# A change to a kernel

A Trainium2 kernel in Tile. Each change is traced through the code before it is run; then its result is given, and at the end why.

## The reference

~~~python
import math
import jax, jax.numpy as jnp
from jax import lax
import numpy as np
D_MODEL = 1024
BATCH = 1
SEQ = 1024
DEPTH = 2
N_MIXERS = 2
N_HEADS = 8
QK_HEAD_DIM = 128
V_HEAD_DIM = 128
KV_RANK = 256
IDX_HEADS = 8
IDX_HEAD_DIM = 64
TOPK_MAX = 256
Q_BLOCK = 128
A_IN = N_HEADS * QK_HEAD_DIM + KV_RANK + IDX_HEADS * IDX_HEAD_DIM + IDX_HEAD_DIM + IDX_HEADS
GMLP_HALF = 2 * D_MODEL
GMLP_GROUPS = 8
GMLP_GROUP_DIM = GMLP_HALF // GMLP_GROUPS
CHUNK = 128
D_FF = -(-8 * D_MODEL // (3 * 256)) * 256
N_MOD = 6
EPS = 1e-6
N_A = (DEPTH + 1) // 2
N_B = DEPTH // 2
kernel_name = 'hybrid_dsa_gmlp_swiglu_adaln'
def rmsnorm(x, g):
    xf = x.astype(jnp.float32)
    y = xf * lax.rsqrt(jnp.mean(xf * xf, axis=-1, keepdims=True) + EPS)
    return (y * g.astype(jnp.float32)).astype(x.dtype)
def layernorm(x, g, b):
    xf = x.astype(jnp.float32)
    mu = jnp.mean(xf, axis=-1, keepdims=True)
    xc = xf - mu
    var = jnp.mean(xc * xc, axis=-1, keepdims=True)
    return (xc * lax.rsqrt(var + EPS) * g.astype(jnp.float32) + b.astype(jnp.float32)).astype(x.dtype)
def modulate(h, shift, scale):
    return h * (1 + scale[:, None, :]) + shift[:, None, :]
def dsa_mixer(h, w_in, g_kv, g_kidx, b_kidx, w_uk, w_uv, w_o):
    B, T, _ = h.shape
    proj = h @ w_in
    o1 = N_HEADS * QK_HEAD_DIM
    o2 = o1 + KV_RANK
    o3 = o2 + IDX_HEADS * IDX_HEAD_DIM
    o4 = o3 + IDX_HEAD_DIM
    q = proj[..., :o1].reshape(B, T, N_HEADS, QK_HEAD_DIM)
    c_kv = rmsnorm(proj[..., o1:o2], g_kv)
    q_idx = proj[..., o2:o3].reshape(B, T, IDX_HEADS, IDX_HEAD_DIM)
    k_idx = layernorm(proj[..., o3:o4], g_kidx, b_kidx)
    w_idx = proj[..., o4:] * (IDX_HEADS ** -0.5 * IDX_HEAD_DIM ** -0.5)
    q_lat = jnp.einsum('bthd,hdr->bthr', q, w_uk) * (QK_HEAD_DIM ** -0.5)
    top_k = min(TOPK_MAX, T // 4)
    nb = T // Q_BLOCK
    key_pos = jnp.arange(T)
    def to_blocks(a):
        return a.reshape(B, nb, Q_BLOCK, *a.shape[2:]).swapaxes(0, 1)
    def block(args):
        qi_b, wi_b, ql_b, start = args
        q_pos = start + jnp.arange(Q_BLOCK)
        causal = key_pos[None, :] <= q_pos[:, None]
        logits = jnp.einsum('bqhd,bsd->bqhs', qi_b, k_idx).astype(jnp.float32)
        score = jnp.einsum('bqhs,bqh->bqs', jax.nn.relu(logits), wi_b.astype(jnp.float32))
        score = jnp.where(causal[None], score, -jnp.inf)
        _, idx = lax.top_k(score, top_k)
        valid = idx <= q_pos[None, :, None]
        c_sel = jax.vmap(lambda cb, ib: cb[ib])(c_kv, idx)
        att = jnp.einsum('bqhr,bqkr->bqhk', ql_b, c_sel).astype(jnp.float32)
        att = jnp.where(valid[:, :, None, :], att, -jnp.inf)
        p = jax.nn.softmax(att, axis=-1).astype(c_sel.dtype)
        return jnp.einsum('bqhk,bqkr->bqhr', p, c_sel)
    starts = jnp.arange(nb, dtype=jnp.int32) * Q_BLOCK
    o_lat = lax.map(block, (to_blocks(q_idx), to_blocks(w_idx), to_blocks(q_lat), starts))
    o_lat = o_lat.swapaxes(0, 1).reshape(B, T, N_HEADS, KV_RANK)
    o = jnp.einsum('bthr,hrd->bthd', o_lat, w_uv).reshape(B, T, N_HEADS * V_HEAD_DIM)
    return o @ w_o
def gmlp_mixer(h, w_in, ln_g, ln_b, w_s, b_s, w_out):
    B, T, _ = h.shape
    z = jax.nn.gelu(h @ w_in, approximate=False)
    u = z[..., :GMLP_HALF]
    v = layernorm(z[..., GMLP_HALF:], ln_g, ln_b)
    nc = T // CHUNK
    v = v.reshape(B, nc, CHUNK, GMLP_GROUPS, GMLP_GROUP_DIM)
    w_causal = w_s * jnp.tril(jnp.ones((CHUNK, CHUNK), dtype=w_s.dtype))
    mixed = jnp.einsum('gts,bcsge->bctge', w_causal, v) + b_s.T[:, :, None]
    y = u * mixed.reshape(B, T, GMLP_HALF)
    return y @ w_out
def swiglu(h, w_gate, w_up, w_down):
    return (jax.nn.silu(h @ w_gate) * (h @ w_up)) @ w_down
def setup_inputs(seed: int = 0) -> dict:
    key = jax.random.key(seed)
    ks = jax.random.split(key, 24)
    f32 = jnp.float32
    nrm = lambda k, shape, s: jax.random.normal(k, shape, f32) * s
    D = D_MODEL
    return {
        'x': nrm(ks[0], (BATCH, SEQ, D), 1.0),
        'c': nrm(ks[1], (BATCH, D), 1.0),
        'mod_w': nrm(ks[2], (DEPTH, D, N_MOD * D), 0.5 * D ** -0.5),
        'mod_b': nrm(ks[3], (DEPTH, N_MOD * D), 0.02),
        'norm_mix_g': 1.0 + nrm(ks[4], (DEPTH, D), 0.02),
        'norm_ffn_g': 1.0 + nrm(ks[5], (DEPTH, D), 0.02),
        'a_w_in': nrm(ks[6], (N_A, D, A_IN), D ** -0.5),
        'a_g_kv': 1.0 + nrm(ks[7], (N_A, KV_RANK), 0.02),
        'a_g_kidx': 1.0 + nrm(ks[8], (N_A, IDX_HEAD_DIM), 0.02),
        'a_b_kidx': nrm(ks[9], (N_A, IDX_HEAD_DIM), 0.02),
        'a_w_uk': nrm(ks[10], (N_A, N_HEADS, QK_HEAD_DIM, KV_RANK), QK_HEAD_DIM ** -0.5),
        'a_w_uv': nrm(ks[11], (N_A, N_HEADS, KV_RANK, V_HEAD_DIM), KV_RANK ** -0.5),
        'a_w_o': nrm(ks[12], (N_A, N_HEADS * V_HEAD_DIM, D), (N_HEADS * V_HEAD_DIM) ** -0.5),
        'b_w_in': nrm(ks[13], (N_B, D, 2 * GMLP_HALF), D ** -0.5),
        'b_ln_g': 1.0 + nrm(ks[14], (N_B, GMLP_HALF), 0.02),
        'b_ln_b': nrm(ks[15], (N_B, GMLP_HALF), 0.02),
        'b_w_s': nrm(ks[16], (N_B, GMLP_GROUPS, CHUNK, CHUNK), 0.5 * CHUNK ** -0.5),
        'b_b_s': 1.0 + nrm(ks[17], (N_B, GMLP_GROUPS, CHUNK), 0.1),
        'b_w_out': nrm(ks[18], (N_B, GMLP_HALF, D), GMLP_HALF ** -0.5),
        'ffn_w_gate': nrm(ks[19], (DEPTH, D, D_FF), D ** -0.5),
        'ffn_w_up': nrm(ks[20], (DEPTH, D, D_FF), D ** -0.5),
        'ffn_w_down': nrm(ks[21], (DEPTH, D_FF, D), D_FF ** -0.5),
        'final_g': 1.0 + nrm(ks[22], (D,), 0.02),
    }
def reference(x, c, mod_w, mod_b, norm_mix_g, norm_ffn_g, a_w_in, a_g_kv, a_g_kidx, a_b_kidx,
              a_w_uk, a_w_uv, a_w_o, b_w_in, b_ln_g, b_ln_b, b_w_s, b_b_s, b_w_out,
              ffn_w_gate, ffn_w_up, ffn_w_down, final_g):
    c_act = jax.nn.silu(c)
    for layer in range(DEPTH):
        mod = c_act @ mod_w[layer] + mod_b[layer]
        sh1, sc1, g1, sh2, sc2, g2 = jnp.split(mod, N_MOD, axis=-1)
        h = modulate(rmsnorm(x, norm_mix_g[layer]), sh1, sc1)
        j = layer // N_MIXERS
        if layer % N_MIXERS == 0:
            y = dsa_mixer(h, a_w_in[j], a_g_kv[j], a_g_kidx[j], a_b_kidx[j],
                          a_w_uk[j], a_w_uv[j], a_w_o[j])
        else:
            y = gmlp_mixer(h, b_w_in[j], b_ln_g[j], b_ln_b[j], b_w_s[j], b_b_s[j], b_w_out[j])
        x = x + g1[:, None, :] * y
        h = modulate(rmsnorm(x, norm_ffn_g[layer]), sh2, sc2)
        x = x + g2[:, None, :] * swiglu(h, ffn_w_gate[layer], ffn_w_up[layer], ffn_w_down[layer])
    return rmsnorm(x, final_g)
_drawn_inputs = setup_inputs
def setup_inputs(seed=0):
    import zlib
    import numpy as np
    out = dict(_drawn_inputs(seed))
    spreads = {}
    factors = {'norm_mix_g': 6.774,
     'norm_ffn_g': 6.822,
     'a_g_kv': 8.0,
     'a_g_kidx': 8.0,
     'a_b_kidx': 8.0,
     'b_ln_g': 47.854,
     'b_ln_b': 47.556,
     'final_g': 8.227,
     'b_b_s': 3.395}
    for name, (base, spread) in spreads.items():
        noise = np.random.default_rng([zlib.crc32(name.encode()), seed]).standard_normal(out[name].shape)
        drawn = base * np.exp(spread * noise) if base else spread * noise
        out[name] = __import__('jax').numpy.asarray(drawn.astype(out[name].dtype))
    for name, factor in factors.items():
        out[name] = (out[name] * factor).astype(out[name].dtype)
    return out
~~~

## The kernel

This version passes the check below. Parts that the changes do not touch are left out, as marked.

~~~python
from contextlib import ExitStack
import concourse.bass as bass
import concourse.tile as tile
from concourse import mybir
from concourse.masks import make_identity
from concourse._compat import with_exitstack
F32 = mybir.dt.float32
F32R = mybir.dt.float32r
BF16 = mybir.dt.bfloat16
I32 = mybir.dt.int32
I16 = mybir.dt.int16
AF = mybir.ActivationFunctionType
ALU = mybir.AluOpType
PSUM = bass.MemoryType.PSUM
DRAM = bass.MemoryType.DRAM
P = 128
D = 1024
T = 1024
KT = 8
CW = 512
NH = 8
NB = 8
TOPK = 256
FT = 22
GE = 16
EPS = 1e-6
NEG = -3.0e38
ATT_SCALE = 128 ** -0.5
IDX_SCALE = (8 ** -0.5) * (64 ** -0.5)
VSTEP = (1, 2)
SKEW = 4
SK1 = 3
SK0 = 2
V_MODB, V_NMIX, V_NFFN, V_FIN, V_GKV, V_LNG, V_LNB, V_N = 0, 96, 112, 128, 136, 138, 154, 170
@with_exitstack
def trunk(ctx, tc, xT, c, modT, vec, kgb, w_idx, w_a, wuk, wuv, wo, wg, wu, wd,
          bwu, bwv, bwo, bws, bbs, outT):
    nc = tc.nc
    PE, DVE, ACT, POOL, SP = nc.tensor, nc.vector, nc.scalar, nc.gpsimd, nc.sync
    cst = ctx.enter_context(tc.tile_pool(name="cst", bufs=1))
    pg = ctx.enter_context(tc.tile_pool(name="pg", bufs=37))
    wrp = ctx.enter_context(tc.tile_pool(name="wrp", bufs=2))
    wsp = ctx.enter_context(tc.tile_pool(name="wsp", bufs=8))
    tmp = ctx.enter_context(tc.tile_pool(name="tmp", bufs=4))
    sm = ctx.enter_context(tc.tile_pool(name="sm", bufs=4))
    psa = ctx.enter_context(tc.tile_pool(name="psa", bufs=4, space=PSUM))
    psb = ctx.enter_context(tc.tile_pool(name="psb", bufs=4, space=PSUM))
    drm = ctx.enter_context(tc.tile_pool(name="drm", bufs=1, space=DRAM))
    def page(name, dt=F32):
        return pg.tile([P, 1024], dt, name=name, tag="pg")
    def t2(name, dt=F32):
        return tmp.tile([P, CW], dt, name=name, tag="t2")
    def pa(name):
        return psa.tile([P, CW], F32, name=name, tag="pa")
    def pb(name):
        return psb.tile([P, CW], F32, name=name, tag="pb")
    def hl(name):
        t = pg.tile([P, 2, CW], F32R, name=name, tag="pg")
        return t[:, 0, :], t[:, 1, :]
    def f(ap):
        return ap.bitcast(F32)
    def split_w(src, n, name, pool=None, eng=None, rpool=None):
        pl_, tag = pool or (wsp, "ws")
        rp, rtag = rpool or (wrp, "wr")
        r = rp.tile([P, 1024], F32, name=name + "r", tag=rtag)
        SP.dma_start(r[:, :n], src)
        h = pl_.tile([P, 1024], F32R, name=name + "h", tag=tag)
        l = pl_.tile([P, 1024], F32R, name=name + "l", tag=tag)
        ACT.copy(h[:, :n], r[:, :n])
        (eng or DVE).tensor_sub(l[:, :n], r[:, :n], f(h[:, :n]))
        return h, l
    def kslices(hl, n, w=P):
        h, l = hl
        return [(h[:, k * w:(k + 1) * w], l[:, k * w:(k + 1) * w]) for k in range(n)]
    def mm3(ps, st, mv, first, last):
        sh, sl = st
        mh, ml = mv
        PE.matmul(ps, sh, mh, start=first, stop=False)
        PE.matmul(ps, sh, ml, start=False, stop=False)
        PE.matmul(ps, sl, mh, start=False, stop=last)
    def acc_mm(ps, sts, mvs):
        n = len(sts)
        for i in range(n):
            mm3(ps, sts[i], mvs[i], i == 0, i == n - 1)
    def evac(ps, hi, lo):
        ACT.copy(hi, ps)
        DVE.tensor_sub(lo, ps, f(hi))
    SUM_ENG = {1: POOL, 2: POOL, 5: DVE, 6: POOL, 7: POOL}
    LO_ENG = {1: DVE, 2: DVE, 3: DVE, 4: POOL, 5: DVE, 6: DVE, 7: POOL}
    UA_ENG = POOL
    ident = cst.tile([P, P], F32, name="ident")
    make_identity(nc, ident)
    ones = cst.tile([P, P], F32, name="ones")
    DVE.memset(ones, 1.0)
    V = cst.tile([P, V_N], F32, name="V")
# ... lines 96 to 100 left out
    modv = [cst.tile([P, 48], F32, name=f"modv{l}") for l in range(2)]
    asc = [[cst.tile([P, KT], F32, name=f"asc{l}{s}") for s in range(2)] for l in range(2)]
    def mod_dot(l, j, m=None):
        if m is None:
            m = wrp.tile([P, 1024], F32, name="md", tag="wr")
        SP.dma_start(m, modT[l, j])
        dot = sm.tile([P, 1], F32, name="dot")
        DVE.scalar_tensor_tensor(m, m, 1.0, cact, op0=ALU.mult, op1=ALU.mult, accum_out=dot)
        DVE.tensor_add(modv[l][:, j:j + 1], dot, V[:, V_MODB + 48 * l + j:V_MODB + 48 * l + j + 1])
    def mod_a(l, s, k):
        gcol = (V_NFFN if s else V_NMIX) + 8 * l + k
        j = 24 * s + 8 + k
        DVE.scalar_tensor_tensor(asc[l][s][:, k:k + 1], modv[l][:, j:j + 1], 1.0, V[:, gcol:gcol + 1],
                                 op0=ALU.add, op1=ALU.mult)
    def rsqrt_small(v, n):
        s = sm.tile([P, 8], F32, name="rs_s")
        ACT.activation(s[:, :n], v, AF.Sqrt)
        y0 = sm.tile([P, 8], F32, name="rs_y0")
        DVE.reciprocal(y0[:, :n], s[:, :n])
        t = sm.tile([P, 8], F32, name="rs_t")
        DVE.tensor_mul(t[:, :n], y0[:, :n], y0[:, :n])
        DVE.scalar_tensor_tensor(t[:, :n], t[:, :n], -0.5, v, op0=ALU.mult, op1=ALU.mult)
        y = sm.tile([P, 8], F32, name="rs_y")
        DVE.scalar_tensor_tensor(y[:, :n], t[:, :n], 1.5, y0[:, :n], op0=ALU.add, op1=ALU.mult)
        return y
    def rstd_bcast(xs, n_feat, acc=None, sqs=None, mid=None):
# ... lines 127 to 136 left out
        v = sm.tile([P, 8], F32, name="var")
# ... lines 138 to 143 left out
        dg = t2("dg")
        DVE.tensor_mul(dg.rearrange("p (b t) -> p b t", b=4), ident[:, None, :].to_broadcast([P, 4, P]),
                       y[:, :4, None].to_broadcast([P, 4, P]))
        rb = pb("rb")
        PE.matmul(rb, ones, dg, start=True, stop=True)
        return rb
    def norm_k(x, rb, a, sh, k):
        xr = t2("xr")
        DVE.tensor_mul(xr, x, rb)
        h = t2("hf")
        ACT.activation(h, xr, AF.Identity, scale=a[:, k:k + 1], bias=sh[:, k:k + 1])
        hi, lo = hl("h")
        ACT.copy(hi, h)
        (POOL if k % 2 else DVE).tensor_sub(lo, h, f(hi))
        return hi, lo
    def norm_chunk(xp, ch, a, sh):
        cs = slice(ch * CW, ch * CW + CW)
        rb = rstd_bcast([x[:, cs] for x in xp], D)
        return [norm_k(xp[k][:, cs], rb, a, sh, k) for k in range(KT)]
    x0 = [page("x0") for _ in range(KT)]
    for ch in range(2):
# ... lines 165 to 169 left out
    for ch in range(2):
        cs = slice(ch * CW, ch * CW + CW)
        ACT.copy(rbs[:, cs], rstd_bcast([x[:, cs] for x in x0], D, acc0[:, cs], [t[:, cs] for t in sq0]))
    def mod_first(k):
        mod_dot(0, 8 + k, page("md"))
        mod_dot(0, k, page("md"))
        mod_a(0, 0, k)
# ... lines 177 to 180 left out
    kwp = [psa.tile([P, CW], F32, name="kw_ps", tag="pa") for _ in range(2)]
# ... lines 182 to 185 left out
    def q_in(hlk, ch):
        return [t[:, Q0:] for t in hlk] if ch == 0 else hlk
    for k in range(KT):
        for ch in range(2):
# ... lines 190 to 193 left out
        for ch in range(2):
            mm3(kwp[ch][:72], wis[k], h0[ch][k], k == 0, k == KT - 1)
        for (i, ch), p in qip.items():
# ... lines 197 to 199 left out
    for ch in range(2):
# ... lines 201 to 203 left out
    def q_slot(h, ch):
        if ch == 0:
            return qiA[h // 4][:, (h % 4) * 256:(h % 4 + 1) * 256]
        return qiB[h // 2][:, (h % 2) * CW:(h % 2 + 1) * CW]
    def q_out(i, ch, p):
        n = CW if ch else CW - Q0
        q0, q1 = q_slot(2 * i, ch), q_slot(2 * i + 1, ch)
        ACT.copy(q0[0:64], p[0:64, :n])
        DVE.tensor_sub(q0[64:128], p[0:64, :n], f(q0[0:64]))
        ACT.copy(q1[64:128], p[64:128, :n])
        DVE.tensor_sub(q1[0:64], p[64:128, :n], f(q1[64:128]))
    for (i, ch), p in qip.items():
# ... lines 216 to 223 left out
    for ch in range(2):
# ... lines 225 to 228 left out
    gb = cst.tile([P, 2, 64], F32, name="gb")
    SP.dma_start(gb, kgb.to_broadcast([P, 128]).rearrange("p (a d) -> p a d", a=2))
    mv = cst.tile([P, NB, 2], F32, name="mv")
    for b in range(NB):
        st6 = sm.tile([P, 6], F32, name="st6")
        DVE.bn_stats(st6, kn[:, b, 0:64])
        DVE.bn_aggr(mv[:, b, :], st6)
    kv_ = sm.tile([P, NB], F32, name="kvar")
# ... lines 237 to 246 left out
    aw = cst.tile([P, NB, 8], F32, name="aw")
    sg = cst.tile([P, NB, 8], F32, name="sg")
# ... lines 249 to 252 left out
    for ch in range(2):
# ... lines 254 to 257 left out
    ckv = [(page("ch", F32R), page("cl", F32R)) for _ in range(2)]
    def ckv_chunk(ch):
        cs = slice(ch * CW, ch * CW + CW)
        craw = page("cr").rearrange("p (a t) -> p a t", a=2)
        for i in range(2):
            p = pb("c_ps")
            acc_mm(p, wc[i], h0[ch])
            ACT.copy(craw[:, i, :], p)
        rb = rstd_bcast([craw[:, i, :] for i in range(2)], 256)
        for i in range(2):
            cr = craw[:, i, :]
            DVE.scalar_tensor_tensor(cr, cr, V[:, V_GKV + i:V_GKV + i + 1], rb, op0=ALU.mult, op1=ALU.mult)
            ACT.copy(ckv[i][0][:, cs], cr)
            POOL.tensor_sub(ckv[i][1][:, cs], cr, f(ckv[i][0][:, cs]))
    ckv_chunk(0)
    blocks = list(range(2, NB))
    ng = len(blocks)
    groups = ((0, 1), (2, 3), (4, 5))
    sc, bias = {}, {}
    p24 = page("sc")
    sc[2], sc[4] = p24[:, :384], p24[:, 384:1024]
    for qb in (3, 5):
        sc[qb] = page("sc")[:, :(qb + 1) * P]
    for qb in (6, 7):
        sc[qb] = wsp.tile([P, 1024], F32, name="scw", tag="ws")[:, :(qb + 1) * P]
    for qbs in ((3, 2, 1, 0), (5, 4), (7, 6)):
        t = pg.tile([P, 2048], BF16, name="bias", tag="pg")
        o = 0
        for qb in qbs:
            bias[qb] = t[:, o:o + (qb + 1) * P]
            o += (qb + 1) * P
    for qb in range(2):
        n = (qb + 1) * P
        POOL.memset(bias[qb], 0.0)
        dgn = bias[qb][:, qb * P:n]
        POOL.affine_select(out=dgn, in_=dgn, compare_op=ALU.is_ge, fill=NEG, base=0,
                           pattern=[[-1, P]], channel_multiplier=1)
    def idx_scores(qb):
        n = (qb + 1) * P
        s_ = sc[qb]
        for s0 in range(0, n, CW):
            w = min(CW, n - s0)
            for h in range(8):
                p = pa("lg_ps")
                c0 = (qb - 4) * P if qb >= 4 else (qb - 2) * P
                q = q_slot(h, qb // 4)[:, c0:c0 + P]
                PE.matmul(p[:, :w], q, kiH[:, s0:s0 + w], start=True, stop=False)
                PE.matmul(p[:, :w], q, kiL[:, s0:s0 + w], start=False, stop=True)
                r = p
                ACT.activation(r[:, :w], p[:, :w], AF.Relu, scale=aw[:, qb, h:h + 1])
                if h == 0:
                    DVE.tensor_scalar(s_[:, s0:s0 + w], r[:, :w], sg[:, qb, 0:1], None, op0=ALU.mult)
                else:
                    DVE.scalar_tensor_tensor(s_[:, s0:s0 + w], r[:, :w], sg[:, qb, h:h + 1], s_[:, s0:s0 + w],
                                             op0=ALU.mult, op1=ALU.add)
        dgn = s_[:, qb * P:n]
        POOL.affine_select(out=dgn, in_=dgn, compare_op=ALU.is_ge, fill=NEG, base=0,
                           pattern=[[-1, P]], channel_multiplier=1)
    er = pg.tile([P, 2, 1024], BF16, name="er", tag="pg")
    cnt = cst.tile([P, ng], F32, name="cnt")
    sgn = cst.tile([P, ng], F32, name="sgn")
    nth = cst.tile([P, ng], F32, name="nth")
    cand = cst.tile([P, ng], I32, name="cand")
    rej = cst.tile([P, ng], I32, name="rej")
    need = cst.tile([P, ng], F32, name="need")
    lim = cst.tile([P, ng], F32, name="lim")
    for i, qb in enumerate(blocks):
        POOL.memset(lim[:, i:i + 1], float(2 * TOPK - (qb + 1) * P))
    def count_ge(i, th):
        DVE.tensor_scalar(bias[blocks[i]], sc[blocks[i]], th, None, op0=ALU.is_ge, op1=ALU.add,
                          accum_out=cnt[:, i:i + 1])
    def topk_high(g):
        gs = slice(g[0], g[-1] + 1)
        for i in g:
            count_ge(i, 0.0)
        DVE.tensor_scalar(cand[:, gs], cnt[:, gs], float(TOPK), -1.0, op0=ALU.is_lt, op1=ALU.mult)
        DVE.tensor_scalar(cand[:, gs], cand[:, gs], 1 << 30, None, op0=ALU.bitwise_xor)
        for bit in range(30, 15, -1):
            DVE.tensor_scalar(nth[:, gs], f(cand[:, gs]), -0.999999, -2.0 ** -125, op0=ALU.mult, op1=ALU.add)
            for i in g:
                hw = sc[blocks[i]].bitcast(BF16).rearrange("p (n u) -> p n u", u=2)[:, :, 1]
                ACT.activation(bias[blocks[i]], hw, AF.Sign, bias=nth[:, i:i + 1], scale=1.0,
                               accum_out=sgn[:, i:i + 1])
            DVE.tensor_tensor(rej[:, gs], sgn[:, gs], lim[:, gs], op=ALU.is_lt)
            DVE.tensor_scalar(rej[:, gs], rej[:, gs], float(1 << bit), None, op0=ALU.mult)
            DVE.scalar_tensor_tensor(cand[:, gs], rej[:, gs], 1 << (bit - 1), cand[:, gs],
                                     op0=ALU.bitwise_xor, op1=ALU.bitwise_xor)
    def topk_low(g):
        gs = slice(g[0], g[-1] + 1)
        for bit in range(15, -1, -1):
            for i in g:
                count_ge(i, f(cand[:, i:i + 1]))
            DVE.tensor_scalar(rej[:, gs], cnt[:, gs], float(TOPK), float(1 << bit), op0=ALU.is_lt, op1=ALU.mult)
            DVE.scalar_tensor_tensor(cand[:, gs], rej[:, gs], (1 << bit) >> 1, cand[:, gs],
                                     op0=ALU.bitwise_xor, op1=ALU.bitwise_xor)
        for i in g:
            qb = blocks[i]
            n = (qb + 1) * P
            th = f(cand[:, i:i + 1])
            e, rk = er[:, 0, :n], er[:, 1, :n].bitcast(I16)
            DVE.tensor_scalar(bias[qb], sc[qb], th, None, op0=ALU.is_gt, op1=ALU.add, accum_out=cnt[:, i:i + 1])
            DVE.tensor_scalar(need[:, i:i + 1], cnt[:, i:i + 1], -1.0, float(TOPK), op0=ALU.mult, op1=ALU.add)
            DVE.tensor_scalar(e, sc[qb], th, None, op0=ALU.is_equal)
            DVE.tensor_tensor_scan(rk, e, e, 0.0, op0=ALU.add, op1=ALU.bypass)
            DVE.scalar_tensor_tensor(e, rk, need[:, i:i + 1], e, op0=ALU.is_le, op1=ALU.mult)
            DVE.scalar_tensor_tensor(bias[qb], bias[qb], -1.0, e, op0=ALU.add, op1=ALU.add)
            ACT.activation(bias[qb], bias[qb], AF.Copy, scale=-NEG)
    q_d = drm.tile([NH, P, T], F32, name="q_d")
    o_d = drm.tile([NH, P, CW], F32, name="o_d")
    WQ = {}
    def q_load(h):
        if h < NH:
            WQ[h] = kslices(split_w(w_a[h], 1024, "wq", eng=POOL), KT)
    def q_proj(h):
        w = WQ[h]
        q = wsp.tile([P, 1024], F32, name="qT", tag="ws")
        for ch in range(2):
            p = pb("q_ps")
            acc_mm(p, w, h0[ch])
            ACT.copy(q[:, ch * CW:(ch + 1) * CW], p)
        SP.dma_start(q_d[h], q)
        q_load(h + 1)
    mod_q = [(0, j) for j in range(16, 48)] + [(1, j) for j in range(48)]
    def filler(n=3, pages=False):
        for _ in range(n):
            if mod_q:
                mod_dot(*mod_q.pop(0), page("md") if pages else None)
    q_load(0)
    for i in groups[0]:
        idx_scores(blocks[i])
    for i in groups[2]:
        idx_scores(blocks[i])
    ckv_chunk(1)
    for h in range(0, 1):
        q_proj(h)
    for i in groups[1]:
        idx_scores(blocks[i])
    for h in range(1, 8):
        q_proj(h)
    topk_high(groups[0])
    topk_high(groups[2])
    topk_low(groups[0])
    topk_high(groups[1])
    topk_low(groups[2])
    topk_low(groups[1])
    def split_pg(src, n, name):
        r = wrp.tile([P, 1024], F32, name=name + "r", tag="wr")
        SP.dma_start(r[:, :n], src)
        h, l = hl(name)
        ACT.copy(h[:, :n], r[:, :n])
        POOL.tensor_sub(l[:, :n], r[:, :n], f(h[:, :n]))
        return h, l
    K = [[None] * NH for _ in range(2)]
    VV = [[None] * 4 for _ in range(2)]
    def prep(h, ch):
        cs = slice(ch * CW, ch * CW + CW)
        hp = h // 2
        wk = kslices(split_pg(wuk[h], 256, "wk"), 2)
        K[ch][h] = kh, kl = hl("k")
        p = pa("k_ps")
        acc_mm(p, wk, [(a[:, cs], b[:, cs]) for a, b in ckv])
        evac(p, kh, kl)
        if h % 2 == 0:
            wv = kslices(split_pg(wuv[hp], 512, "wv"), 2, 256)
            VV[ch][hp] = vh, vl = page("vh", F32R), page("vl", F32R)
            for b2 in range(2):
                p = pa("v_ps")
                for s in range(2):
                    b = 4 * ch + 2 * b2 + s
                    acc_mm(p[:, s * 256:(s + 1) * 256],
                           [(hh[:, b * P:(b + 1) * P], ll[:, b * P:(b + 1) * P]) for hh, ll in ckv], wv)
                evac(p, vh[:, b2 * CW:(b2 + 1) * CW], vl[:, b2 * CW:(b2 + 1) * CW])
        q = t2("q")
        SP.dma_start(q, q_d[h, :, cs])
        qh, ql = hl("q")
        ACT.copy(qh, q)
        POOL.tensor_sub(ql, q, f(qh))
        return qh, ql
    def scores(h, ch, q, Sp):
        qh, ql = q
        for qs in range(4):
            qb = 4 * ch + qs
            n = (qb + 1) * P
            if n > CW or qs in (0, 3):
                S = wsp.tile([P, 1024], F32, name="S", tag="ws")
                off = 0
            else:
                off = qs * (qs + 1) // 2 * P
            S_ = S[:, off:off + n]
            Sp.append(S_)
            nm = sm.tile([P, 4], F32, name="nm")
            for ci, s0 in enumerate(range(0, n, CW)):
                w_ = min(CW, n - s0)
                kh, kl = K[ci][h]
                p = pa("s_ps")
                mm3(p[:, :w_], (qh[:, qs * P:(qs + 1) * P], ql[:, qs * P:(qs + 1) * P]),
                    (kh[:, :w_], kl[:, :w_]), True, True)
                DVE.tensor_tensor_reduce(S_[:, s0:s0 + w_], p[:, :w_], bias[qb][:, s0:s0 + w_], 1.0,
                                         (nm[:, 0:1] if ci else NEG), ALU.add, ALU.max,
                                         accum_out=nm[:, ci:ci + 1])
                lastc = ci
            DVE.tensor_scalar(nm[:, 2:3], nm[:, lastc:lastc + 1], -ATT_SCALE, None, op0=ALU.mult)
            den = sm.tile([P, 2], F32, name="den")
            ACT.activation(S_, S_, AF.Exp, bias=nm[:, 2:3], scale=ATT_SCALE, accum_out=den[:, 0:1])
            DVE.reciprocal(den[:, 1:2], den[:, 0:1])
            ACT.activation(S_, S_, AF.Copy, scale=den[:, 1:2])
            yield
    oB = []
    def values(h, ch, Sp):
        nsb = 4 * (ch + 1)
        po = pa("o_ps")
        for sb in range(nsb):
            q0 = max(0, sb - 4 * ch)
            p = pb("pt_ps")
            for qs in range(q0, 4):
                PE.transpose(p[:, qs * P:(qs + 1) * P], Sp[qs][:, sb * P:(sb + 1) * P], ident)
            c0 = q0 * P
            ph, pl = hl("pT")
            ACT.copy(ph[:, c0:], p[:, c0:])
            DVE.tensor_sub(pl[:, c0:], p[:, c0:], f(ph[:, c0:]))
            vo = (sb % 4) * 256 + (h % 2) * P
            vh, vl = VV[sb // 4][h // 2]
            mm3(po[:, c0:], (vh[:, vo:vo + P], vl[:, vo:vo + P]),
                (ph[:, c0:], pl[:, c0:]), sb == 0, sb == nsb - 1)
            yield
        if ch:
            oh, ol = hl("o")
            evac(po, oh, ol)
            oB.append((oh, ol))
        else:
            o = t2("o")
            ACT.copy(o, po)
            SP.dma_start(o_d[h], o)
    units = [(h, ch) for ch in range(2) for h in range(NH)]
    qs_ = {0: prep(*units[0])}
    Sps = {}
    def steps(g, n):
        for _ in range(n):
            next(g, None)
    for u in range(len(units) + 1):
        if u + 1 < len(units):
            qs_[u + 1] = prep(*units[u + 1])
        sg_ = vg_ = None
        if u < len(units):
            Sps[u] = []
            sg_ = scores(*units[u], qs_.pop(u), Sps[u])
        if u:
            vg_ = values(*units[u - 1], Sps.pop(u - 1))
        for _ in range(5):
            if vg_ is not None:
                steps(vg_, VSTEP[units[u - 1][1]])
            if sg_ is not None:
                steps(sg_, 1)
        if vg_ is not None:
            steps(vg_, 10)
        if u < len(units) and units[u][1]:
            filler(3)
    for k in range(KT):
        mod_a(0, 1, k)
    x1 = [page("x1") for _ in range(KT)]
    def residual(ps, xk, ch, gate, src=None):
        cs = slice(ch * CW, ch * CW + CW)
        DVE.scalar_tensor_tensor(xk[:, cs], ps, gate, (xk[:, cs] if src is None else src), op0=ALU.mult, op1=ALU.add)
    g_d = drm.tile([FT, P, T], F32, name="g_d")
    def mv_new():
        return {j: [] for j in range(1, 8)}
    def part(raw, op, other, eng, eng2):
        hi, lo = hl("mv")
        if op is None:
            s = raw
        else:
            s = t2("ms")
            eng.tensor_tensor(s, raw, other, op=op)
        ACT.copy(hi, s)
        eng2.tensor_sub(lo, s, f(hi))
        return hi, lo
    def norm_raw(x, rb, a, sh, k, h):
        xr = t2("xr")
        DVE.tensor_mul(xr, x, rb)
        ACT.activation(h, xr, AF.Identity, scale=a[:, k:k + 1], bias=sh[:, k:k + 1])
    def moving(xp, ch, a, sh, B, mid=None):
        cs = slice(ch * CW, ch * CW + CW)
        rb = rstd_bcast([x[:, cs] for x in xp], D, mid=mid)
# ... lines 541 to 560 left out
    x_d = [drm.tile([KT, P, T], F32, name="x_d") for _ in range(2)]
    def x_save(x, ch):
        cs = slice(ch * CW, ch * CW + CW)
        for k in range(KT):
            SP.dma_start(x_d[0][k, :, cs], x[k][:, cs])
    def ffn(l, x, B, pieces, filler):
        H = CW
        def load(i):
            r = []
            for src in (wg, wu):
                t = wrp.tile([P, 1024], F32, name="wgu", tag="wr")
                SP.dma_start(t, src[l, i])
                r += [t[:, :H], t[:, H:]]
            return r
        def combo(r, j, i):
# ... lines 576 to 578 left out
            t = wsp.tile([P, 2, H], F32R, name="wst", tag="ws")
            if o[1] is None:
                s = o[0]
            else:
                s = tmp.tile([P, H], F32, name="wsum", tag="wt", bufs=2)
# ... lines 584 to 587 left out
        def prod(ps, r, j, i):
            w = r[j] if isinstance(r, dict) else combo(r, j, i)
            for k in range(4):
                sh, sl = w[k]
                mh, ml = B[j][k]
                PE.matmul(ps, sh, mh, start=k == 0, stop=False)
                PE.matmul(ps, sh, ml, start=False, stop=False)
                PE.matmul(ps, sl, mh, start=False, stop=k == 3)
        def early(i, r, X):
            p4, p2 = pa("p4"), pa("p2")
            prod(p4, r, 4, i)
            ACT.copy(X[:, :CW], p4)
            prod(p2, r, 2, i)
            ACT.copy(X[:, CW:], p2)
            return X
        def late(i, r, X):
# ... lines 604 to 607 left out
            if X is None:
                X = early(i, r, page("uv"))
            Y = page("gu")
# ... lines 611 to 634 left out
        def pre(i):
            r = load(i)
            es[i] = {4: combo(r, 4, i), 2: combo(r, 2, i)}
# ... lines 638 to 651 left out
        def get(pi, i, ch):
            r = t2("ga")
            SP.dma_start(r, g_d[starts[pi] + i, :, ch * CW:(ch + 1) * CW])
            hi, lo = hl("act")
            ACT.copy(hi, r)
            (POOL if i % 2 else DVE).tensor_sub(lo, r, f(hi))
            return hi, lo
        act = {}
        todo = [(pi, i, ch) for pi, nf in enumerate(pieces) for ch in range(2) for i in range(nf)]
        def fetch(n):
            for _ in range(n):
                if todo:
                    k = todo.pop(0)
                    act[k] = get(*k)
# ... lines 666 to 683 left out
    PIECES = [6, 6, 5, 5]
    M0 = mv_new()
    for ch in range(2):
        if ch == 0:
            os_ = []
            for h in range(NH):
                o = t2("o")
                SP.dma_start(o, o_d[h])
                oh, ol = hl("o")
                ACT.copy(oh, o)
                POOL.tensor_sub(ol, o, f(oh))
                os_.append((oh, ol))
        else:
            os_ = oB
# ... lines 698 to 704 left out
        if ch:
# ... lines 706 to 710 left out
    for ch in F0:
# ... lines 712 to 718 left out
    z_d = drm.tile([NB, P, 2 * D], F32, name="z_d")
    st = cst.tile([P, NB, 4, 6], F32, name="zst")
# ... lines 721 to 733 left out
    zmv = cst.tile([P, NB, 2], F32, name="zmv")
    for b in range(NB):
        DVE.bn_aggr(zmv[:, b, :], st[:, b].rearrange("p a s -> p (a s)"))
    zv = sm.tile([P, NB], F32, name="zvar")
    DVE.tensor_scalar(zv, zmv[:, :, 1], EPS, None, op0=ALU.add)
    zr_ = rsqrt_small(zv, NB)
    zr = cst.tile([P, NB], F32, name="zr")
    DVE.tensor_copy(zr, zr_)
    M1 = mv_new()
    for g in range(8):
        ws3 = pg.tile([P, 8, P], F32, name="ws3", tag="pg")
        wc = sm.tile([P, 2, P], F32R, name="wc", bufs=2)
        SP.dma_start(ws3[:, 0, :], bws[:, g * P:(g + 1) * P])
        POOL.affine_select(out=ws3[:, 0, :], in_=ws3[:, 0, :], compare_op=ALU.is_ge, fill=0.0, base=0,
                           pattern=[[1, P]], channel_multiplier=-1)
# ... lines 749 to 811 left out
    for ch in F1:
        cs = slice(ch * CW, ch * CW + CW)
        rb = rstd_bcast([x[:, cs] for x in x1], D)
# ... lines 815 to 818 left out
def _layout(i):
    import numpy as np
    def ca(a):
        return np.ascontiguousarray(a)
    def wt(w, width=128):
        k, m = w.shape
        return ca(w.reshape(k // 128, 128, m // width, width).transpose(2, 1, 0, 3)).reshape(m // width, 128, -1)
    def cols(v):
        return np.reshape(v, (-1, 128)).T
# ... lines 828 to 855 left out
def kernel(**inputs):
# ... lines 857 to 861 left out
    args = [nc.dram_tensor(n, a.shape, mybir.dt.from_np(a.dtype), kind="ExternalInput").ap()
            for n, a in arrays.items()]
    args.append(nc.dram_tensor("outT", (8, 128, 1024), F32, kind="ExternalOutput").ap())
    with tile.TileContext(nc) as tc:
# ... lines 866 to 870 left out
~~~

## The check

Each version is built for the chip and then run in the instruction-level simulator with its race detector on. The run must end, and the outputs must be finite and agree with the reference within bounds. A version can fail by a data race, a semaphore race, a deadlock, NaN or inf, wrong values, a read of memory that it has not written, or a refusal by the build. The simulator fills memory that was never written with NaN and refuses most reads of bytes that still belong to an earlier tile. Tile gives a tile its slot at its first write; tiles of one tag take their slots in the order in which the code first writes them, while other ready work may be reordered; a deadlock over slots is found when the kernel is built.

## Change 1, to the kernel above

~~~diff
--- before.py
+++ after.py
@@ -27,7 +27,12 @@
 NEG = -3.0e38
 ATT_SCALE = 128 ** -0.5
 IDX_SCALE = (8 ** -0.5) * (64 ** -0.5)
-VSTEP = (1, 2)
+RG = {"w": 2, "k": 3, "k0": 2, "v": 2, "v0": 2, "q": 2, "pT": 5, "o": 2}
+TK = ((1, 0), (1, 1), (0, 0), (1, 2), (0, 1), (0, 2))
+EV = 0
+FIL = (0, 0, 2)
+LOW_ACT = (1, 3, 5)
+HIGH_DVE = (0,2,4)
 SKEW = 4
 SK1 = 3
 SK0 = 2
@@ -54,9 +59,9 @@
         return psa.tile([P, CW], F32, name=name, tag="pa")
     def pb(name):
         return psb.tile([P, CW], F32, name=name, tag="pb")
-    def hl(name):
+    def hl(name, full=False):
         t = pg.tile([P, 2, CW], F32R, name=name, tag="pg")
-        return t[:, 0, :], t[:, 1, :]
+        return (t[:, 0, :], t[:, 1, :], t) if full else (t[:, 0, :], t[:, 1, :])
     def f(ap):
         return ap.bitcast(F32)
     def split_w(src, n, name, pool=None, eng=None, rpool=None):
@@ -226,7 +231,7 @@
         for b in range(4):
             PE.transpose(p[:, b * 72:(b + 1) * 72], kw[:72, (ch * 4 + b) * P:(ch * 4 + b + 1) * P], ident[:72, :72])
         DVE.tensor_copy(knat[:, ch * 288:(ch + 1) * 288], p[:, :288])
-    gb = cst.tile([P, 2, 64], F32, name="gb")
+    gb = t2("gb")[:, :128].rearrange("p (a d) -> p a d", a=2)
     SP.dma_start(gb, kgb.to_broadcast([P, 128]).rearrange("p (a d) -> p a d", a=2))
     mv = cst.tile([P, NB, 2], F32, name="mv")
     for b in range(NB):
@@ -310,9 +315,7 @@
                 else:
                     DVE.scalar_tensor_tensor(s_[:, s0:s0 + w], r[:, :w], sg[:, qb, h:h + 1], s_[:, s0:s0 + w],
                                              op0=ALU.mult, op1=ALU.add)
-        dgn = s_[:, qb * P:n]
-        POOL.affine_select(out=dgn, in_=dgn, compare_op=ALU.is_ge, fill=NEG, base=0,
-                           pattern=[[-1, P]], channel_multiplier=1)
+        mask_diag(qb, NEG)
     er = pg.tile([P, 2, 1024], BF16, name="er", tag="pg")
     cnt = cst.tile([P, ng], F32, name="cnt")
     sgn = cst.tile([P, ng], F32, name="sgn")
@@ -321,9 +324,16 @@
     rej = cst.tile([P, ng], I32, name="rej")
     need = cst.tile([P, ng], F32, name="need")
     lim = cst.tile([P, ng], F32, name="lim")
+    liml = cst.tile([P, ng], F32, name="liml")
+    scli = cst.tile([P, ng], I32, name="scl")
+    scl = f(scli)
+    thr = cst.tile([P, ng], F32, name="thr")
+    UNIT = 2.0 ** -22
+    EXPM = 0x7F800000
     for i, qb in enumerate(blocks):
-        POOL.memset(lim[:, i:i + 1], float(2 * TOPK - (qb + 1) * P))
-    def count_ge(i, th):
+        POOL.memset(lim[:, i:i + 1], float(TOPK if i in HIGH_DVE else 2 * TOPK - (qb + 1) * P))
+        POOL.memset(liml[:, i:i + 1], float((qb + 1) * P - (2 * TOPK if i in LOW_ACT else TOPK)))
+    def count_ge(i, th, cnt=cnt):
         DVE.tensor_scalar(bias[blocks[i]], sc[blocks[i]], th, None, op0=ALU.is_ge, op1=ALU.add,
                           accum_out=cnt[:, i:i + 1])
     def topk_high(g):
@@ -335,6 +345,9 @@
         for bit in range(30, 15, -1):
             DVE.tensor_scalar(nth[:, gs], f(cand[:, gs]), -0.999999, -2.0 ** -125, op0=ALU.mult, op1=ALU.add)
             for i in g:
+                if i in HIGH_DVE:
+                    count_ge(i, f(cand[:, i:i + 1]), sgn)
+                    continue
                 hw = sc[blocks[i]].bitcast(BF16).rearrange("p (n u) -> p n u", u=2)[:, :, 1]
                 ACT.activation(bias[blocks[i]], hw, AF.Sign, bias=nth[:, i:i + 1], scale=1.0,
                                accum_out=sgn[:, i:i + 1])
@@ -342,18 +355,40 @@
             DVE.tensor_scalar(rej[:, gs], rej[:, gs], float(1 << bit), None, op0=ALU.mult)
             DVE.scalar_tensor_tensor(cand[:, gs], rej[:, gs], 1 << (bit - 1), cand[:, gs],
                                      op0=ALU.bitwise_xor, op1=ALU.bitwise_xor)
+    def mask_diag(qb, fill):
+        dgn = sc[qb][:, qb * P:(qb + 1) * P]
+        POOL.affine_select(out=dgn, in_=dgn, compare_op=ALU.is_ge, fill=fill, base=0,
+                           pattern=[[-1, P]], channel_multiplier=1)
     def topk_low(g):
         gs = slice(g[0], g[-1] + 1)
+        hb = cand.bitcast(BF16).rearrange("p (n u) -> p n u", u=2)[:, gs, 1]
+        DVE.tensor_scalar(nth[:, gs], hb, -1.0, None, op0=ALU.mult)
+        DVE.tensor_scalar(rej[:, gs], nth.bitcast(I32)[:, gs], EXPM, EXPM, op0=ALU.bitwise_and, op1=ALU.bitwise_xor)
+        DVE.tensor_scalar(scli[:, gs], rej[:, gs], 227 << 23, None, op0=ALU.min)
+        DVE.tensor_mul(nth[:, gs], nth[:, gs], scl[:, gs])
+        DVE.tensor_scalar(thr[:, gs], cand[:, gs], 0.0, -65535.0 * UNIT, op0=ALU.is_lt, op1=ALU.mult)
+        DVE.tensor_scalar(thr[:, gs], thr[:, gs], 32767.5 * UNIT, None, op0=ALU.add)
+        for i in g:
+            s_ = sc[blocks[i]]
+            mask_diag(blocks[i], 0.0)
+            ACT.activation(s_, s_, AF.Identity, scale=scl[:, i:i + 1], bias=nth[:, i:i + 1])
+            mask_diag(blocks[i], -1.0)
         for bit in range(15, -1, -1):
             for i in g:
-                count_ge(i, f(cand[:, i:i + 1]))
-            DVE.tensor_scalar(rej[:, gs], cnt[:, gs], float(TOPK), float(1 << bit), op0=ALU.is_lt, op1=ALU.mult)
-            DVE.scalar_tensor_tensor(cand[:, gs], rej[:, gs], (1 << bit) >> 1, cand[:, gs],
-                                     op0=ALU.bitwise_xor, op1=ALU.bitwise_xor)
+                s_, th = sc[blocks[i]], thr[:, i:i + 1]
+                if i in LOW_ACT:
+                    ACT.activation(bias[blocks[i]], s_, AF.Sign, bias=th, scale=-1.0, accum_out=sgn[:, i:i + 1])
+                else:
+                    DVE.tensor_scalar(bias[blocks[i]], s_, th, None, op0=ALU.is_lt, op1=ALU.add,
+                                      accum_out=sgn[:, i:i + 1])
+            DVE.tensor_tensor(need[:, gs], sgn[:, gs], liml[:, gs], op=ALU.is_gt)
+            DVE.tensor_scalar(need[:, gs], need[:, gs], -float(1 << bit) * UNIT, float(1 << bit) * UNIT / 2,
+                              op0=ALU.mult, op1=ALU.add)
+            DVE.tensor_add(thr[:, gs], thr[:, gs], need[:, gs])
         for i in g:
             qb = blocks[i]
             n = (qb + 1) * P
-            th = f(cand[:, i:i + 1])
+            th = thr[:, i:i + 1]
             e, rk = er[:, 0, :n], er[:, 1, :n].bitcast(I16)
             DVE.tensor_scalar(bias[qb], sc[qb], th, None, op0=ALU.is_gt, op1=ALU.add, accum_out=cnt[:, i:i + 1])
             DVE.tensor_scalar(need[:, i:i + 1], cnt[:, i:i + 1], -1.0, float(TOPK), op0=ALU.mult, op1=ALU.add)
@@ -363,7 +398,9 @@
             DVE.scalar_tensor_tensor(bias[qb], bias[qb], -1.0, e, op0=ALU.add, op1=ALU.add)
             ACT.activation(bias[qb], bias[qb], AF.Copy, scale=-NEG)
     q_d = drm.tile([NH, P, T], F32, name="q_d")
-    o_d = drm.tile([NH, P, CW], F32, name="o_d")
+    o_d = drm.tile([2, NH, P, 2, CW], F32, name="o_d")
+    k_d = drm.tile([NH, P, 2, 768], F32, name="k_d")
+    v_d = drm.tile([NH // 2, P, 2, 1536], F32, name="v_d")
     WQ = {}
     def q_load(h):
         if h < NH:
@@ -383,60 +420,105 @@
             if mod_q:
                 mod_dot(*mod_q.pop(0), page("md") if pages else None)
     q_load(0)
-    for i in groups[0]:
-        idx_scores(blocks[i])
-    for i in groups[2]:
+    for i in groups[0] + groups[1]:
         idx_scores(blocks[i])
     ckv_chunk(1)
     for h in range(0, 1):
         q_proj(h)
-    for i in groups[1]:
+    for i in groups[2]:
         idx_scores(blocks[i])
     for h in range(1, 8):
         q_proj(h)
-    topk_high(groups[0])
-    topk_high(groups[2])
-    topk_low(groups[0])
-    topk_high(groups[1])
-    topk_low(groups[2])
-    topk_low(groups[1])
+    for w, g in TK:
+        (topk_high if w else topk_low)(groups[g])
+    rings = {}
+    def ring(name, n):
+        if name not in rings:
+            rings[name] = [[pg.tile([P, 2, CW], F32R, name="rg" + name, tag="pg") for _ in range(n)], 0]
+        r = rings[name]
+        t = r[0][r[1] % n]
+        r[1] += 1
+        return t[:, 0, :], t[:, 1, :], t
     def split_pg(src, n, name):
         r = wrp.tile([P, 1024], F32, name=name + "r", tag="wr")
         SP.dma_start(r[:, :n], src)
-        h, l = hl(name)
+        h, l, _ = ring("w", RG["w"])
         ACT.copy(h[:, :n], r[:, :n])
         POOL.tensor_sub(l[:, :n], r[:, :n], f(h[:, :n]))
         return h, l
-    K = [[None] * NH for _ in range(2)]
-    VV = [[None] * 4 for _ in range(2)]
-    def prep(h, ch):
-        cs = slice(ch * CW, ch * CW + CW)
+    K, VV = {}, {}
+    PASS = ((0, 4), (4, 2), (6, 2))
+    def flat(t):
+        return t.rearrange("p a t -> p (a t)")
+    def evac2(p, hi, lo):
+        if not EV:
+            return evac(p, hi, lo)
+        w = p.shape[-1]
+        r = t2("er")
+        ACT.copy(r[:, :w], p)
+        if EV == 1:
+            ACT.copy(hi, p)
+        else:
+            POOL.tensor_copy(hi, r[:, :w])
+        POOL.tensor_sub(lo, r[:, :w], f(hi))
+    def prep(h, ps_):
+        qb0, nq = PASS[ps_]
+        tw = nq * P
+        cs = slice(qb0 * P, qb0 * P + tw)
         hp = h // 2
         wk = kslices(split_pg(wuk[h], 256, "wk"), 2)
-        K[ch][h] = kh, kl = hl("k")
+        if ps_:
+            k0h, k0l, k0 = ring("k0", RG["k0"])
+            POOL.dma_start(k0, k_d[h, :, :, :CW])
+            K[0] = (k0h, k0l)
+        kh, kl, kt = ring("k", RG["k"])
+        o = (qb0 * P) % CW
+        if ps_ == 2:
+            POOL.dma_start(kt[:, :, :o], k_d[h, :, :, CW:CW + o])
         p = pa("k_ps")
-        acc_mm(p, wk, [(a[:, cs], b[:, cs]) for a, b in ckv])
-        evac(p, kh, kl)
+        acc_mm(p[:, :tw], wk, [(a[:, cs], b[:, cs]) for a, b in ckv])
+        evac2(p[:, :tw], kh[:, o:o + tw], kl[:, o:o + tw])
+        K[1 if ps_ else 0] = (kh, kl)
+        if ps_ < 2:
+            SP.dma_start(k_d[h, :, :, cs], f(kt[:, :, o:o + tw]))
+        kk = dict(K)
         if h % 2 == 0:
             wv = kslices(split_pg(wuv[hp], 512, "wv"), 2, 256)
-            VV[ch][hp] = vh, vl = page("vh", F32R), page("vl", F32R)
-            for b2 in range(2):
+            if ps_:
+                v0 = [flat(ring("v0", 2 * RG["v0"])[2]) for _ in range(2)]
+                for i in range(2):
+                    POOL.dma_start(v0[i], v_d[hp, :, i, :1024])
+                VV[0] = v0
+            vh, vl = [flat(ring("v", 2 * RG["v"])[2]) for _ in range(2)]
+            b0 = qb0 % 4
+            if ps_ == 2:
+                for i, t in enumerate((vh, vl)):
+                    POOL.dma_start(t[:, :b0 * 256], v_d[hp, :, i, 1024:1024 + b0 * 256])
+            for b2 in range(nq // 2):
                 p = pa("v_ps")
                 for s in range(2):
-                    b = 4 * ch + 2 * b2 + s
+                    b = qb0 + 2 * b2 + s
                     acc_mm(p[:, s * 256:(s + 1) * 256],
                            [(hh[:, b * P:(b + 1) * P], ll[:, b * P:(b + 1) * P]) for hh, ll in ckv], wv)
-                evac(p, vh[:, b2 * CW:(b2 + 1) * CW], vl[:, b2 * CW:(b2 + 1) * CW])
+                e0 = (b0 + 2 * b2) * 256
+                evac2(p, vh[:, e0:e0 + CW], vl[:, e0:e0 + CW])
+            VV[1 if ps_ else 0] = (vh, vl)
+            if ps_ < 2:
+                for i, t in enumerate((vh, vl)):
+                    SP.dma_start(v_d[hp, :, i, qb0 * 256:(qb0 + nq) * 256], f(t[:, b0 * 256:(b0 + nq) * 256]))
         q = t2("q")
-        SP.dma_start(q, q_d[h, :, cs])
-        qh, ql = hl("q")
-        ACT.copy(qh, q)
-        POOL.tensor_sub(ql, q, f(qh))
-        return qh, ql
-    def scores(h, ch, q, Sp):
+        SP.dma_start(q[:, :tw], q_d[h, :, cs])
+        qh, ql, _ = ring("q", RG["q"])
+        ACT.copy(qh[:, :tw], q[:, :tw])
+        POOL.tensor_sub(ql[:, :tw], q[:, :tw], f(qh[:, :tw]))
+        return (qh, ql), kk, dict(VV)
+    def scores(ps_, q, KK, Sp):
+        qb0, nq = PASS[ps_]
         qh, ql = q
-        for qs in range(4):
-            qb = 4 * ch + qs
+        den = sm.tile([P, 4], F32, name="den")
+        Sp.append(den)
+        for qs in range(nq):
+            qb = qb0 + qs
             n = (qb + 1) * P
             if n > CW or qs in (0, 3):
                 S = wsp.tile([P, 1024], F32, name="S", tag="ws")
@@ -448,7 +530,7 @@
             nm = sm.tile([P, 4], F32, name="nm")
             for ci, s0 in enumerate(range(0, n, CW)):
                 w_ = min(CW, n - s0)
-                kh, kl = K[ci][h]
+                kh, kl = KK[ci]
                 p = pa("s_ps")
                 mm3(p[:, :w_], (qh[:, qs * P:(qs + 1) * P], ql[:, qs * P:(qs + 1) * P]),
                     (kh[:, :w_], kl[:, :w_]), True, True)
@@ -457,64 +539,87 @@
                                          accum_out=nm[:, ci:ci + 1])
                 lastc = ci
             DVE.tensor_scalar(nm[:, 2:3], nm[:, lastc:lastc + 1], -ATT_SCALE, None, op0=ALU.mult)
-            den = sm.tile([P, 2], F32, name="den")
-            ACT.activation(S_, S_, AF.Exp, bias=nm[:, 2:3], scale=ATT_SCALE, accum_out=den[:, 0:1])
-            DVE.reciprocal(den[:, 1:2], den[:, 0:1])
-            ACT.activation(S_, S_, AF.Copy, scale=den[:, 1:2])
+            ACT.activation(S_, S_, AF.Exp, bias=nm[:, 2:3], scale=ATT_SCALE, accum_out=den[:, qs:qs + 1])
             yield
-    oB = []
-    def values(h, ch, Sp):
-        nsb = 4 * (ch + 1)
+    def values(h, ps_, VT, Sp):
+        qb0, nq = PASS[ps_]
+        tw = nq * P
+        per = CW // tw
+        nsb = qb0 + nq
+        den, Sp = Sp[0], Sp[1:]
+        rd = sm.tile([P, 4], F32, name="rd")
+        DVE.reciprocal(rd[:, :nq], den[:, :nq])
+        dg = tmp.tile([P, CW], F32, name="dgo", tag="wt", bufs=2)
+        POOL.tensor_mul(dg[:, :tw].rearrange("p (b t) -> p b t", b=nq), ident[:, None, :].to_broadcast([P, nq, P]),
+                        rd[:, :nq, None].to_broadcast([P, nq, P]))
         po = pa("o_ps")
-        for sb in range(nsb):
-            q0 = max(0, sb - 4 * ch)
+        for sg in range(0, nsb, per):
             p = pb("pt_ps")
-            for qs in range(q0, 4):
-                PE.transpose(p[:, qs * P:(qs + 1) * P], Sp[qs][:, sb * P:(sb + 1) * P], ident)
-            c0 = q0 * P
-            ph, pl = hl("pT")
-            ACT.copy(ph[:, c0:], p[:, c0:])
-            DVE.tensor_sub(pl[:, c0:], p[:, c0:], f(ph[:, c0:]))
-            vo = (sb % 4) * 256 + (h % 2) * P
-            vh, vl = VV[sb // 4][h // 2]
-            mm3(po[:, c0:], (vh[:, vo:vo + P], vl[:, vo:vo + P]),
-                (ph[:, c0:], pl[:, c0:]), sb == 0, sb == nsb - 1)
+            ph, pl, _ = ring("pT", RG["pT"])
+            rg = []
+            for j in range(per):
+                sb = sg + j
+                q0 = max(0, sb - qb0)
+                for qs in range(q0, nq):
+                    c = j * tw + qs * P
+                    PE.transpose(p[:, c:c + P], Sp[qs][:, sb * P:(sb + 1) * P], ident)
+                rg.append((j * tw + q0 * P, (j + 1) * tw))
+            cp = [(0, CW)] if per == 2 and rg[1][0] == tw else rg
+            for c0, c1 in cp:
+                ACT.copy(ph[:, c0:c1], p[:, c0:c1])
+                DVE.tensor_sub(pl[:, c0:c1], p[:, c0:c1], f(ph[:, c0:c1]))
+            for j in range(per):
+                sb = sg + j
+                c0, c1 = rg[j]
+                vo = (sb % 4) * 256 + (h % 2) * P
+                vh, vl = VT[sb // 4]
+                mm3(po[:, c0 - j * tw:tw], (vh[:, vo:vo + P], vl[:, vo:vo + P]),
+                    (ph[:, c0:c1], pl[:, c0:c1]), sb == 0, sb == nsb - 1)
             yield
-        if ch:
-            oh, ol = hl("o")
-            evac(po, oh, ol)
-            oB.append((oh, ol))
-        else:
-            o = t2("o")
-            ACT.copy(o, po)
-            SP.dma_start(o_d[h], o)
-    units = [(h, ch) for ch in range(2) for h in range(NH)]
-    qs_ = {0: prep(*units[0])}
-    Sps = {}
+        rb = pb("rdb")
+        PE.matmul(rb[:, :tw], ones, dg[:, :tw], start=True, stop=True)
+        o = t2("o")
+        ACT.copy(o[:, :tw], po[:, :tw])
+        DVE.tensor_mul(o[:, :tw], o[:, :tw], rb[:, :tw])
+        oh, ol, ot = ring("o", RG["o"])
+        ACT.copy(oh[:, :tw], o[:, :tw])
+        POOL.tensor_sub(ol[:, :tw], o[:, :tw], f(oh[:, :tw]))
+        c0 = qb0 * P % CW
+        SP.dma_start(o_d[qb0 // 4, h, :, :, c0:c0 + tw], f(ot[:, :, :tw]))
+    units = [(h, ps_) for ps_ in range(len(PASS)) for h in range(NH)]
+    pre_ = {0: prep(*units[0])}
+    Sps, VTs = {}, {}
     def steps(g, n):
         for _ in range(n):
             next(g, None)
     for u in range(len(units) + 1):
         if u + 1 < len(units):
-            qs_[u + 1] = prep(*units[u + 1])
+            pre_[u + 1] = prep(*units[u + 1])
         sg_ = vg_ = None
         if u < len(units):
             Sps[u] = []
-            sg_ = scores(*units[u], qs_.pop(u), Sps[u])
+            q, KK, VTs[u] = pre_.pop(u)
+            sg_ = scores(units[u][1], q, KK, Sps[u])
         if u:
-            vg_ = values(*units[u - 1], Sps.pop(u - 1))
+            vg_ = values(*units[u - 1], VTs.pop(u - 1), Sps.pop(u - 1))
         for _ in range(5):
             if vg_ is not None:
-                steps(vg_, VSTEP[units[u - 1][1]])
+                steps(vg_, 1)
             if sg_ is not None:
                 steps(sg_, 1)
         if vg_ is not None:
             steps(vg_, 10)
-        if u < len(units) and units[u][1]:
-            filler(3)
-    for k in range(KT):
-        mod_a(0, 1, k)
+        if u < len(units):
+            filler(FIL[units[u][1]], True)
+    o_in = [[], []]
+    def o_load(ch):
+        for h in range(NH):
+            oh, ol, ot = hl("o", True)
+            POOL.dma_start(ot, o_d[ch, h])
+            o_in[ch].append((oh, ol))
+    o_load(0)
     x1 = [page("x1") for _ in range(KT)]
+    o_load(1)
     def residual(ps, xk, ch, gate, src=None):
         cs = slice(ch * CW, ch * CW + CW)
         DVE.scalar_tensor_tensor(xk[:, cs], ps, gate, (xk[:, cs] if src is None else src), op0=ALU.mult, op1=ALU.add)
@@ -684,17 +789,7 @@
     PIECES = [6, 6, 5, 5]
     M0 = mv_new()
     for ch in range(2):
-        if ch == 0:
-            os_ = []
-            for h in range(NH):
-                o = t2("o")
-                SP.dma_start(o, o_d[h])
-                oh, ol = hl("o")
-                ACT.copy(oh, o)
-                POOL.tensor_sub(ol, o, f(oh))
-                os_.append((oh, ol))
-        else:
-            os_ = oB
+        os_ = o_in[ch]
         for m in range(KT):
             w = kslices(split_w(wo[m], 1024, "wo", eng=POOL), KT)
             xs = t2("xs")
@@ -702,6 +797,11 @@
             p = pa("y_ps")
             acc_mm(p, w, os_)
             residual(p, x1[m], ch, modv[0][:, 16 + m:17 + m], xs)
+            if ch == 0:
+                filler(1, True)
+        if ch == 0:
+            for k in range(KT):
+                mod_a(0, 1, k)
         if ch:
             F0 = ffn(0, x1, M0, PIECES, lambda: filler(3, True))
             next(F0)
@@ -862,7 +962,7 @@
     args = [nc.dram_tensor(n, a.shape, mybir.dt.from_np(a.dtype), kind="ExternalInput").ap()
             for n, a in arrays.items()]
     args.append(nc.dram_tensor("outT", (8, 128, 1024), F32, kind="ExternalOutput").ap())
-    with tile.TileContext(nc) as tc:
+    with tile.TileContext(nc, schedule_with_timeline_sim=True) as tc:
         trunk(tc, *args)
     r = run_bass_kernel_spmd(nc, [arrays], core_ids=[0])
     o = np.asarray(r.results[0]["outT"])
~~~

### Trace

1. Hunks, in order.
- Constants `RG`, `TK`, `EV`, `FIL`, `LOW_ACT`, `HIGH_DVE`; `VSTEP` goes.
- `hl(full=True)` also returns the tile.
- `gb` moves from `cst` to tag `t2`.
- `mask_diag` on `sc[qb]` replaces the inline select.
- New `liml`, `scli`, `thr` in `cst`; `lim` is split by engine.
- `topk_high`: rows 0, 2, 4 count on VectorE.
- `topk_low`: scores are rescaled in place, then bisected.
- DRAM `o_d` grows; `k_d` and `v_d` are new. The order of scoring and top-k changes.
- Rings of tag `pg`; attention runs in three passes; normalisation moves after the value matmul, using tag `wt`, `pb` and `sm`.
- `o_load` reloads outputs; fillers and `mod_a` move; `schedule_with_timeline_sim=True`.

2. Names. `idx_scores` calls `mask_diag` before its definition in the text, but the first call of `idx_scores` comes after `q_load(0)`, so the closure is bound. `for sg in range(...)` in `values` is local and does not touch the `sg` tile. Two-value callers of `hl` still get two values.

3. `gb` in a four-slot rotating tag: can it be held too long? It is written by DMA and consumed in omitted lines before the score phase. No t2 tile is visible between `gb` and that use; the omitted lines decide the rest.

4. `topk_high`. For i=0, `sgn` holds a count and `lim` is 256; `rej` is count < 256. For i=1, `sgn` is a sign sum and `lim` is 512-n. `count_ge(i, f(cand...), sgn)` compares full scores with the candidate, the test the old low phase made. A negative start is -1 ^ 2^30 = 0xBFFFFFFF, a finite float, and its low ones keep the comparison on the upper half. Consistent.

5. Rescaling in `topk_low`. After bit 16 the upper half of `cand` is final; beyond dropping a rejected bit 16, the last xor touches only bit 15. `hb` has shape [128,2], as has `nth[:, gs]`. `rej` is the complemented exponent, 255-e, so `scl` is 2^(128-e) and hb*scl lies in [2,4) in magnitude, where one fp32 step is 2^-22 = `UNIT`. Does VectorE's fp32 arithmetic spoil the integer `min`? The Trainium skill says integers are exact only below 2^24, but these are multiples of 2^23 with at most eight significant bits, so they convert exactly. The and/xor are bitwise and exact.

6. Could the -3e38 mask overflow when scaled? `mask_diag(blocks[i], 0.0)` comes before the activation, and -1.0 is filled after it. Thresholds stay within 65535*2^-22, about 0.0156, so -1.0 stays below every one. The multiplication is by a power of two, and the subtraction is exact for scores sharing the upper half. With hb = 0 the clamp gives 2^100, still finite for ordinary scores. No inf arises.

7. Bisection. A positive row starts at 32767.5 units, a negative one at -65535+32767.5 = -32767.5. A VectorE row moves down when count_lt > n-256, that is count_ge < 256. A ScalarE row has 2*count_lt-n > n-512, the same condition, and half-unit thresholds meet no score in the interval. Bit 15 moves ±16384, bit 1 moves ±1, bit 0 moves ±0.5 and lands on an integer. Thus `is_equal` on the transformed scores finds the exact boundary, and `th` is taken from `thr`. Top-k semantics hold.

8. Order `TK`: high 0, high 1, low 0, high 2, low 1, low 2. Each group's high precedes its low, and columns `gs` are disjoint. `er` is shared but tracked. In tag `ws`, sc[6] and sc[7] plus two weight pairs and one qT make 7 of 8.

9. Rings: does an overwrite precede a read in program order? Iteration u runs prep(u+1), then scores(u) and values(u-1). q: slot (u+1)%2 against u%2. k: three slots. V advances per head pair: at odd u, prep takes pair (u+1)/2 while values(u-1) reads the preceding pair, the other of two. `dict(K)` and `dict(VV)` snapshot handles across a pass change. w is consumed inside prep. WAR on one tile is Tile's to order.

10. Passes, with numbers. Pass 0: k written 0:512, stored to `k_d` 0:512; v stored 0:1024. Pass 1: qb 4,5, o=0, 256 columns, stored at 512:768; v at 1024:1536. Pass 2: o=256, reads 512:768 and v 1024:1536 from pass 1, computes 256:512 and v 512:1024. Keys needed: w_=128/256 in pass 1, 384/512 in pass 2. Every column is written before it is read.

11. DMA legality. `k0`, `kt`, `v0` and `ot` are F32R destinations from F32 DRAM. The Trainium skill says a float32r destination always casts and that casts belong to GpSimd; these use `POOL.dma_start`. Stores go through `f(...)`, F32 to F32, on SP. Legal.

12. `values`. Pass 1: per=2, sg=0,2,4. At sg=4, rg is (0,256),(384,512); rg[1][0] is not 256, so two separate copies skip the unwritten 256:384. The matmul goes to po[:,128:256]. At sb=0 the full 0:256 starts the group. Last trip of pass 2: sb=6,7, V at 512 and 768 plus the head offset. S tiles: pass 0 packs qs1 at 128:384 and qs2 at 384:768; later passes use two tiles per unit. Bounds hold.

13. Normalisation. `den` has one column per qs, complete since five steps cover at most four yields. `dg` column (b,t) is rd[t,b] on the diagonal; ones.T@dg broadcasts it. The POOL multiply reads only SBUF; the VectorE multiply has one PSUM input, `rb`. The generator's tail runs under `steps(vg_, 10)`.

14. Slots of `pg`: rings 2+3+2+4+4+2+5+2 = 24, ckv 4, bias 3, `cact` 1, total 32 of 37, leaving 5 for transient `md`. Afterwards o_in 16 plus x1 8 plus `md` fits once rings release. o_d: pass 0 fills half 0; passes 1 and 2 fill half 1 at 0:256 and 256:512.

15. Modulation: pass 2 makes 8*2 = 16 dots, j=16..31; residual reads 16+m. The ch 0 loop makes 32..39, then `mod_a(0,1,k)` reads 32+k. Closed before any read.

16. `cst` loses 512 bytes and gains three small tiles; `wt` already exists at that size in `combo`. The scheduler flag's effect is not on the page.

17. No fault followed to an end. The riskiest new access is the pass-2 reload beside freshly computed columns, closed by `SP.dma_start(k_d[h, :, :, cs], f(kt[:, :, o:o + tw]))` in pass 1 with matching ranges. Residual risk lies in slot scheduling under the new flag and the omitted use of `gb`. The forecast is that the check is passed.

Verdict before the run: it passes the check (chance of passing: 77 in 100).

### Result

The version passed the check.

## Why change 1 passed

A near version produced NaN or inf:

~~~text
NonfiniteError: rej_932 has 1 nonfinite elements, 0.390625%
~~~

From that version to this one:

~~~diff
--- before.py
+++ after.py
@@ -326,5 +326,6 @@
     lim = cst.tile([P, ng], F32, name="lim")
     liml = cst.tile([P, ng], F32, name="liml")
-    scl = cst.tile([P, ng], F32, name="scl")
+    scli = cst.tile([P, ng], I32, name="scl")
+    scl = f(scli)
     thr = cst.tile([P, ng], F32, name="thr")
     UNIT = 2.0 ** -22
@@ -364,5 +365,5 @@
         DVE.tensor_scalar(nth[:, gs], hb, -1.0, None, op0=ALU.mult)
         DVE.tensor_scalar(rej[:, gs], nth.bitcast(I32)[:, gs], EXPM, EXPM, op0=ALU.bitwise_and, op1=ALU.bitwise_xor)
-        DVE.tensor_scalar(scl[:, gs], f(rej[:, gs]), 2.0 ** 100, None, op0=ALU.min)
+        DVE.tensor_scalar(scli[:, gs], rej[:, gs], 227 << 23, None, op0=ALU.min)
         DVE.tensor_mul(nth[:, gs], nth[:, gs], scl[:, gs])
         DVE.tensor_scalar(thr[:, gs], cand[:, gs], 0.0, -65535.0 * UNIT, op0=ALU.is_lt, op1=ALU.mult)
~~~

The easiest place to break is a threshold whose upper half is zero or subnormal. Then `hb` has exponent field 0, and `op0=ALU.bitwise_and, op1=ALU.bitwise_xor` with `EXPM` leaves 0x7F800000 in `rej`. As int32 that is 255·2^23; as fp32 it is +inf.

The near version read these bits through `f(rej[:, gs])`. Its message, `rej_932 has 1 nonfinite elements, 0.390625%`, is one element of 256, which fits the [128, 2] slice: likely one query row in one block. The clamp to `2.0 ** 100` would have given a finite result, but the inf was already an operand.

The passing version keeps the operand integer: `DVE.tensor_scalar(scli[:, gs], rej[:, gs], 227 << 23, None, op0=ALU.min)`. Only the clamped word is viewed as float through `scl = f(scli)`, and 227·2^23 read as fp32 is 2^100. The Trainium skill's VectorE page says integers are converted to fp32 and are exact only below 2^24 in general; these words are multiples of 2^23 with at most eight significant bits, so the minimum is exact. That a nonfinite fp32 operand fails the run comes from the message; the bit pattern comes from the code. The near version on a chip: not run.

The trace in hindsight. The forecast was right. Steps 5 and 6 decided it: step 5 showed the integer `min` is exact, and step 6 that "With hb = 0 the clamp gives 2^100". Recounted, 227-127 = 100, so that holds. One sentence of step 13 is false, without effect on the outcome: `values` yields four times in passes 0 and 2 and three times in pass 1, so its tail already runs in the five `steps(vg_, 1)` calls, and `steps(vg_, 10)` finds the generator ended. The gap is that neither step 5 nor step 6 noted that the word being clamped is itself the fp32 pattern of inf, nor that reading `rej` as I32, without `f(...)`, is what keeps it from being read as one; step 17 put the risk in the pass-2 reload instead. The ring sum of 24, the total of 32 and modulation columns 16 to 39 recount correctly. Step 3 rested on omitted lines for `gb`, and step 16 left the scheduler flag open; the pass settles both for the build and the simulator only.

To carry over. When a change manipulates exponent bits to make a scale, work out the word for exponent field 0 and check under which dtype each instruction reads it before the clamp: the complement 0x7F800000 is a plain integer but an fp32 infinity.
